# A change to a kernel

A Trainium2 kernel in Tile. Each change is traced through the code before it is run; then its result is given, and at the end why.

## The inputs

From the reference program:

~~~python
D_MODEL = 1024
BATCH = 1
SEQ = 512
DEPTH = 1
D_FF = 2816
HEAD_DIM = 64
NSA_HEADS = 8
NSA_KV_GROUPS = 2
NSA_HPG = NSA_HEADS // NSA_KV_GROUPS
CMP_BLOCK = 32
CMP_STRIDE = 16
CMP_HIDDEN = 256
SEL_BLOCK = 64
SEL_TOP_N = 16
SEL_Q_BLOCK = 64
WINDOW = 512
WIN_Q_BLOCK = 128
FOX_HEADS = 8
FOX_Q_BLOCK = 128
MEM_LEN = 256
MEM_HEADS = 4
MEM_HEAD_DIM = D_MODEL // MEM_HEADS
NUM_BUCKETS = 32
MAX_DISTANCE = 128
RMS_EPS = 1e-6
NEG_INF = -1e30
FORCE_BONUS = 1e4
NSA_Q = NSA_HEADS * HEAD_DIM
NSA_KV = NSA_KV_GROUPS * HEAD_DIM
FOX_W = FOX_HEADS * HEAD_DIM
IN_SPLITS = (NSA_Q, NSA_KV, NSA_KV, NSA_KV, NSA_KV, NSA_KV, NSA_KV, 3 * NSA_HEADS,
             FOX_W, FOX_W, FOX_W, FOX_HEADS, D_MODEL, D_MODEL)
IN_WIDTH = NSA_Q + 6 * NSA_KV + 3 * NSA_HEADS + 3 * FOX_W + FOX_HEADS + 2 * D_MODEL
DEPTH_2 = 2
N_HEADS = 16
N_KV_HEADS = 4
GROUP = N_HEADS // N_KV_HEADS
ATTN_WIDTH = N_HEADS * HEAD_DIM
KV_WIDTH = N_KV_HEADS * HEAD_DIM
WINDOW_2 = 128
BLOCK = 128
def setup_inputs(seed=0):
    out = dict(first_inputs(seed))
    for name, value in second_inputs(seed + 1).items():
        if name != "x":
            out[name + "_2"] = value
    return out
def setup_inputs(seed=0):
    import zlib
    import numpy as np
    out = dict(_drawn_inputs(seed))
    spreads = {}
    factors = {'ffn1_norm': 6.493,
     'mix_norm': 6.283,
     'cmp_pos_k': 5.714,
     'mem_q_norm': 8.0,
     'mem_kv_norm': 8.0,
     'ffn2_norm': 7.308,
     'norm_g_2': 2.905,
     'attn_sinks_2': 8.0}
    for name, (base, spread) in spreads.items():
        noise = np.random.default_rng([zlib.crc32(name.encode()), seed]).standard_normal(out[name].shape)
        drawn = base * np.exp(spread * noise) if base else spread * noise
        out[name] = __import__('jax').numpy.asarray(drawn.astype(out[name].dtype))
    for name, factor in factors.items():
        out[name] = (out[name] * factor).astype(out[name].dtype)
    return out
~~~

## The kernel

This version passes the check below. Parts that the changes do not touch are left out, as marked.

~~~python
import math
from contextlib import ExitStack
import numpy as np
import concourse.bass as bass
import concourse.tile as tile
from concourse import mybir
from concourse._compat import with_exitstack
F32 = mybir.dt.float32
F32R = mybir.dt.float32r
BF16 = mybir.dt.bfloat16
AF = mybir.ActivationFunctionType
OP = mybir.AluOpType
AX = mybir.AxisListType
P = 128
S = 512
DM = 1024
KD = DM // P
FF = 2816
NF = FF // P
HD = 64
ML = 256
# ... lines 22 to 32 left out
def tile_net(ctx: ExitStack, tc: tile.TileContext, A: dict, out: bass.AP):
    nc = tc.nc
    ctx.enter_context(tc.manual_schedule(engines={mybir.EngineType.PE}))
    pool = ctx.enter_context(tc.tile_pool(name="keep", bufs=1))
    wp = ctx.enter_context(tc.tile_pool(name="w", bufs=3))
    tp = ctx.enter_context(tc.tile_pool(name="tmp", bufs=2))
# ... lines 39 to 41 left out
    def nm(s):
        uid[0] += 1
        return f"{s}_{uid[0]}"
    def area(name, side="left"):
        return tc.tile_pool(name=nm(name), bufs=1, side=side, reuse_waits="tile")
    def bank(tag):
        return ps.tile([P, 512], F32, tag=tag, bufs=2, name=nm(tag))
    def mmb():
        return bank("mm")
    def scb():
        return bank("sc")
    def trb():
        return bank("tr")
    def pvb():
        return bank("pv")
    def tmp(dt=F32):
        return tp.tile([P, S], dt, tag="t", bufs=5, name=nm("t"))
    def small(w, tag):
        return tp.tile([P, w], F32, tag=tag, bufs=4, name=nm(tag))
    def copy(o, i, scale=1.0):
        return nc.scalar.activation(o, i, AF.Copy, scale=scale)
    def low(o, i, h, eng=None):
        (eng or nc.vector).tensor_sub(o, i, h.bitcast(F32))
    def split(oh, ol, t, scale=None):
        if scale is None:
            copy(oh, t)
            low(ol, t, oh)
        else:
            copy(oh, t, scale)
            nc.vector.scalar_tensor_tensor(ol, t, scale, oh.bitcast(F32),
                                           op0=OP.mult, op1=OP.subtract)
# ... lines 73 to 85 left out
    def weights(src, n=DM, out=None, cuts=1):
        raw = wp.tile([P, DM], F32, tag="wr", name=nm("wr"))
        hi, lo = out or (wp.tile([P, DM], F32R, tag="wh", name=nm("wh")),
                         wp.tile([P, DM], F32R, tag="wl", name=nm("wl")))
        for z in range(cuts):
            c = slice(n * z // cuts, n * (z + 1) // cuts)
            nc.sync.dma_start(raw[:, c], src[:, c])
            last_high[0] = copy(hi[:, c], raw[:, c])
            low(lo[:, c], raw[:, c], hi[:, c])
        return hi, lo
    def three(o, sh, sl, mh, ml, start, stop):
        nc.tensor.matmul(o, sh, mh, start=start, stop=False)
        nc.tensor.matmul(o, sh, ml, start=False, stop=False)
        nc.tensor.matmul(o, sl, mh, start=False, stop=stop)
    def gemm_steps(o, src, kts, mh, ml, m=P, ws=None):
        base = 0
        while base < kts:
            n = min(KD, kts - base)
            hi, lo = ws or weights(src[:, base * m : (base + n) * m], n * m)
            ws = None
            for k in range(n):
                c = slice(k * m, (k + 1) * m)
                three(o, hi[:, c], lo[:, c], mh[base + k], ml[base + k],
                      base + k == 0, base + k == kts - 1)
                yield
            base += n
    def gemm(*args, **kw):
        for _ in gemm_steps(*args, **kw):
            pass
    def drain(steps):
        for _ in steps:
            pass
    def advance(steps, n):
        for _ in range(n):
            next(steps)
    class Backlog:
        def __init__(self):
            self.jobs = []
        def add(self, steps, n):
            self.jobs.append([steps, n])
            return self.jobs[-1]
        def left(self):
            return sum(j[1] for j in self.jobs)
        def fill(self, n):
            while n > 0 and self.jobs:
                job = self.jobs[0]
# ... lines 132 to 135 left out
                if job[1] == 0:
                    for _ in job[0]:
                        pass
                    self.jobs.pop(0)
        def need(self, job):
            while job in self.jobs:
                self.fill(1)
    class Unit:
        def __init__(self, scores, turns, products, needs=(), later=0):
            self.scores, self.turns, self.products = scores, turns, products
            self.needs, self.later = needs, later
    def run(units, backlog, tail=6, lag=2, look=2, hold=1):
        slots = sum(len(u.scores) for u in units) + tail
        at = 0
        starts = []
        for u in units:
            starts.append((at, u))
            at += len(u.scores)
        turns = []
        products = []
        slot = 0
        rate = 0.0
        def one_slot(score):
# ... lines 159 to 162 left out
            rate += backlog.left() / max(1, slots - slot)
            half = 2 * int(rate) // 3
            backlog.fill(half)
            if score:
                score()
            if turns and turns[0][0] <= slot:
                _, t, p = turns.pop(0)
                t()
                if p:
                    products.append((slot + hold, p))
            backlog.fill(int(rate) - half)
            rate -= int(rate)
            if products and products[0][0] <= slot:
                products.pop(0)[1]()
        for u in units:
# ... lines 178 to 180 left out
            for t, p in zip(u.turns, u.products):
                turns.append((slot + lag + u.later - 1, t, p))
        while turns or products:
            one_slot(None)
            slot += 1
    def square_in(acc, t, first, last=False, scale=1.0):
        n = t.shape[-1]
        if first:
            nc.scalar.activation(acc, t, AF.Square, scale=scale)
        else:
            q = tmp()
            nc.scalar.activation(q[:, :n], t, AF.Square, scale=scale)
            (nc.vector if last else nc.gpsimd).tensor_add(acc, acc, q[:, :n])
    def rstd_from(v, r):
        n = v.shape[-1]
        lg = tmp()
        nc.scalar.activation(lg[:, :n], v, AF.Ln)
        refined(lg[:, :n], v, r)
    def refined(lg, v, r):
        n = v.shape[-1]
        r0 = tmp()
        nc.scalar.activation(r0[:, :n], lg, AF.Exp, scale=-0.5)
        q = tmp()
        nc.vector.tensor_mul(q[:, :n], r0[:, :n], r0[:, :n])
        nc.vector.scalar_tensor_tensor(q[:, :n], q[:, :n], -0.5, v, op0=OP.mult, op1=OP.mult)
        nc.vector.scalar_tensor_tensor(r, q[:, :n], 1.5, r0[:, :n], op0=OP.add, op1=OP.mult)
    def pieces(acc):
        n = acc.shape[-1]
        ah = tmp(F32R)[:, :n]
        al = tmp(F32R)[:, :n]
        split(ah, al, acc)
        return ah, al
    def total(acc):
# ... lines 214 to 217 left out
        b = scb()
# ... lines 219 to 221 left out
    def rstd(acc, r):
        b = total(acc)
        n = b.shape[-1]
        v = tmp()
        nc.vector.tensor_scalar(v[:, :n], b, 1.0 / DM, EPS, op0=OP.mult, op1=OP.add)
        rstd_from(v[:, :n], r)
    def new_acc():
        return tp.tile([P, S], F32, tag="acc", bufs=2, name=nm("acc"))
    def new_rstd():
        return tp.tile([P, S], F32, tag="rstd", bufs=3, name=nm("rstd"))
    def prep_tile(k, t, gain_col, acc):
        split(xh[k], xl[k], t, gain_col)
        square_in(acc, t, k == 0, k == KD - 1)
    cur = [A["xT"]]
    def residual(body, next_tile):
        nacc = new_acc()
        nxt = dr.tile([DM, S], F32, name=nm("xd"))
        for m in range(KD):
            t = tp.tile([P, S], F32, tag="xs", bufs=3, name=nm("xs"))
            nc.sync.dma_start(t, cur[0][P * m : P * (m + 1), :])
            body(m, t)
            next_tile(m, t, nacc)
            nc.scalar.dma_start(nxt[P * m : P * (m + 1), :], t)
        cur[0] = nxt
        return nacc
    def out_project(src, yh, yl, next_tile, scale=None):
        def body(m, t):
            b = mmb()
            gemm(b, src[m], len(yh), yh, yl)
            if scale is not None:
                nc.vector.scalar_tensor_tensor(t, t, scale[0](m), scale[1], op0=OP.mult,
                                               op1=OP.mult)
            nc.vector.tensor_add(t, t, b)
        return residual(body, next_tile)
    def columns(r, col, n):
        b = trb()
# ... lines 258 to 261 left out
    def token_major_steps(src, col, toks, sh, sl, dst, before=None, early=False):
        banks = [pvb() for _ in range(toks // 2)]
        for q in range(2):
            hi, lo = weights(src[q])
            if before and early and q:
                before()
            for t in range(toks):
                b = banks[t // 2][:, 256 * (t % 2) : 256 * (t % 2) + 256]
                tk = slice(t * P, (t + 1) * P)
                for k4 in range(4):
                    k = 4 * q + k4
                    c = slice(k4 * 256, k4 * 256 + 256)
                    first = k == 0 and t % 2 == 0
                    last = k == KD - 1 and t % 2 == 1
                    mm = nc.tensor.matmul
                    mm(b, sh[k][:, tk], hi[:, c], start=first, stop=False, skip_group_check=True)
                    mm(b, sh[k][:, tk], lo[:, c], start=False, stop=False, skip_group_check=True)
                    mm(b, sl[k][:, tk], hi[:, c], start=False, stop=last, skip_group_check=True)
                    yield
                if q and t % 2:
                    if before and not early and t == 1:
                        before()
                    for z in (t - 1, t):
                        dst(z, banks[z // 2][:, 256 * (z % 2) : 256 * (z % 2) + 256],
                            col[:, z : z + 1])
    def token_major(*args):
        for _ in token_major_steps(*args):
            pass
    def store_v(vt, heads):
        def dst(t, b, col):
            split(vt[:, t, heads[0] : heads[1], 0, :], vt[:, t, heads[0] : heads[1], 1, :],
                  b.rearrange("p (h d) -> p h d", d=HD), col)
# ... lines 294 to 321 stand in the diff
                        for steps in both:
                            advance(steps, 1)
                    for steps in both:
                        drain(steps)
                    held.append((f, pg, pu))
                    continue
                steps = gemm_steps(pg, wgu[f, 0], KD, xh, xl)
                if f == hold:
                    advance(steps, 4)
                    rstd(acc, r)
                    for h in held:
                        up_gate(*h)
                drain(steps)
# ... lines 335 to 351 stand in the diff
            def go():
                if i == 0:
                    st["p"] = pp.tile([P, 1280], F32, tag="P", bufs=2, name=nm("P"))
                    st["nmx"] = small(4, "nmx")
                    st["sm"] = small(4, "sm")
                q, kd, kl = qk()
                pr, nmx, sm = st["p"], st["nmx"], st["sm"]
                n = P * (i + 1)
                b = scb()
                c = slice(P * i, P * (i + 1))
                nc.tensor.matmul(b[:, :n], q[:, c], kd[:, :n], start=True, stop=False)
                nc.tensor.matmul(b[:, :n], q[:, c], kl[:, :n], start=False, stop=not diag)
                if diag:
                    nc.tensor.matmul(b[:, P * i : n], ident_bf, cmask_bf, start=False, stop=True)
                sc = pp.tile([P, S], F32, tag="S", bufs=2, name=nm("S"))
                nc.vector.tensor_tensor_reduce(
                    out=sc[:, :n], in0=b[:, :n], in1=bias(i), op0=OP.add, op1=OP.min,
# ... lines 369 to 372 left out
                if i % 2:
                    g = slice(i - 1, i + 1)
# ... lines 375 to 377 left out
                    for z in (i - 1, i):
                        w = pr[:, OFF[z] : OFF[z] + P * (z + 1)]
                        nc.gpsimd.tensor_scalar(w, w, sm[:, z : z + 1], 1.0, op0=OP.mult,
                                                op1=OP.mult)
            return go
        def turn(j):
            def go():
                pr = st["p"]
                b = trb()
# ... lines 387 to 390 left out
                ph = pp.tile([P, S], F32R, tag="ph", bufs=3, name=nm("ph"))
                pl = tp.tile([P, S], F32R, tag="xs", bufs=3, name=nm("pl"))
                split(ph[:, :n], pl[:, :n], b[:, :n])
                st[j] = ph[:, :n], pl[:, :n]
            return go
        def product(j):
            def go():
                acc_b = open_acc() if j == 0 else open_acc.bank[0]
                ph, pl = st[j]
                nc.tensor.matmul(acc_b[:, P * j :], v(j), ph, start=first and j == 0, stop=False)
                nc.tensor.matmul(acc_b[:, P * j :], v(j), pl, start=False,
                                 stop=last and j == NQ - 1)
                if j == NQ - 1 and close_acc:
                    close_acc(acc_b)
            return go
        n4 = range(NQ)
        return Unit([score(i) for i in n4], [turn(j) for j in n4], [product(j) for j in n4], needs)
    class Accumulator:
        def __init__(self, lead=None):
            self.bank = [None]
            self.lead = lead
        def __call__(self):
            if self.bank[0] is None:
                self.bank[0] = pvb()
                if self.lead:
                    self.lead(self.bank[0])
            return self.bank[0]
    def fold(acc_b, o, e):
# ... lines 419 to 436 stand in the diff
        nc.sync.dma_start(rep, rb.unsqueeze(1).to_broadcast([8, P, 640]))
    def forget(gf, bfc):
        fx = tmp()
        nc.vector.tensor_scalar(fx[0:8, :], gf[0:8, :], bfc, None, op0=OP.add)
        ab = tmp()
        nc.scalar.activation(ab[0:8, :], fx[0:8, :], AF.Abs)
        nc.scalar.activation(ab[0:8, :], ab[0:8, :], AF.Exp, scale=-1.0)
        nc.scalar.activation(ab[0:8, :], ab[0:8, :], AF.Ln, bias=ones[0:8, 0:1])
        nc.vector.scalar_tensor_tensor(fx[0:8, :], fx[0:8, :], 0.0, ab[0:8, :],
                                       op0=OP.min, op1=OP.subtract)
        on8 = tmp()
        nc.vector.memset(on8[0:8, :], 1.0)
        cs = tmp()
        nc.vector.tensor_tensor_scan(cs[0:8, :], on8[0:8, :], fx[0:8, :], 0.0,
                                     op0=OP.mult, op1=OP.add)
        nc.vector.tensor_scalar(cs[0:8, :], cs[0:8, :], -1.0, None, op0=OP.mult)
        cdram = dr.tile([8, S], F32, name="cdram")
        nc.sync.dma_start(cdram, cs[0:8, :])
        return cdram
    def blocks(cp, t, which):
        pos = cp.tile([P, 2, 16], F32, name=nm("pos"))
        nc.sync.dma_start(pos, A["cpos"][which])
        st = cp.tile([P, DM], F32, name=nm("st"))
# ... lines 460 to 462 left out
        for par in range(2):
            for g in range(2):
                for hf in range(2):
                    nc.gpsimd.tensor_tensor(
# ... lines 467 to 470 left out
                        op=OP.add)
        return st
    def compress_steps(mp, sb, which, kch, kcl, vcb, tails):
        b = mmb()
        for q in range(4):
            hi, lo = weights(A["cw1"][which, q])
            for k in range(4):
                c = slice(P * k, P * k + P)
                d = slice(256 * k, 256 * k + 256)
                nc.tensor.matmul(b[:, :256], sb[q][:, c], hi[:, d], start=q + k == 0, stop=False)
                nc.tensor.matmul(b[:, :256], sb[q][:, c], lo[:, d], start=False, stop=q + k == 6)
# ... lines 482 to 484 left out
        cub = tmp()[0:64, :256]
        copy(cub, b[64:128, :256])
        nc.vector.tensor_add(u, b[0:64, :256], cub)
        nc.vector.tensor_mul(cub, u, u)
        nc.vector.tensor_scalar(cub, cub, 0.044715, 1.0, op0=OP.mult, op1=OP.add)
        nc.vector.tensor_mul(cub, cub, u)
        nc.scalar.activation(cub, cub, AF.Tanh, scale=math.sqrt(2.0 / math.pi))
        nc.vector.scalar_tensor_tensor(u, cub, 1.0, u, op0=OP.add, op1=OP.mult)
        def head():
            bt = trb()
# ... lines 495 to 497 left out
            nc.vector.tensor_scalar(hT[:, :P], bt[:, :P], 0.5, None, op0=OP.mult)
            nc.sync.dma_start(w2[:, : 256 - P * which], A["cw2v" if which else "cw2k"])
        def tail():
            b2 = trb()
            if which == 0:
# ... lines 503 to 505 left out
                for g in range(2):
                    rw = slice(64 * g, 64 * g + 64)
                    c = slice(32 * g, 32 * g + 32)
                    copy(kch[:, g, g, :], b2[:, c])
                    low(kcl[rw, g, g, :], b2[rw, c], kch[rw, g, g, :])
            else:
# ... lines 512 to 514 left out
                for g in range(2):
                    rw = slice(32 * g, 32 * g + 32)
                    up = slice(64 + 32 * g, 64 + 32 * g + 32)
                    split(vcb[rw, g, 0, :], vcb[rw, g, 1, :], b2[rw, :64])
                    copy(vcb[up, g, :, :], vcb[rw, g, :, :].bitcast(F32))
        hw = mp.tile([P, S], F32, tag=("on0", "yf5")[which], name=nm("hw"))
        hT, w2 = hw[:, :P], hw[:, P : P + 256]
        tails.extend((head, tail))
    def mixer(acc, rep, next_tile, aside):
        with area("mix") as mp:
            ofh = [mp.tile([P, S], F32R, tag=f"of{k}", name=nm("ofh")) for k in range(4)]
            ofl = [mp.tile([P, S], F32R, tag=f"of{4 + k}", name=nm("ofl")) for k in range(4)]
            spare = [[(tp if t == "acc" else mp).tile([P, S], F32R, tag=t, bufs=1 + (t == "acc"),
# ... lines 528 to 544 left out
            def project_steps(slot, scale, form, *out):
                b = mmb()
                yield from gemm_steps(b, A["mfm"][slot], KD, xh, xl)
                t = tmp()
                if scale is None:
                    nc.vector.tensor_mul(t, b, r)
                else:
                    nc.vector.scalar_tensor_tensor(t, b, scale, r, op0=OP.mult, op1=OP.mult)
                form(*out, t)
            def gate_steps(slot, t):
                b = mmb()
                yield from gemm_steps(b, A["mfm"][slot], KD, xh, xl)
                nc.vector.tensor_mul(t, b, r)
                nc.scalar.activation(t, t, AF.Tanh, scale=0.5)
            def up_steps(t, src, oh, ol):
                b = mmb()
                yield from gemm_steps(b, src, 4, oh, ol)
                nc.vector.scalar_tensor_tensor(t, t, 1.0, b, op0=OP.add, op1=OP.mult)
# ... lines 563 to 565 left out
            def mixed(*jobs):
                for _ in range(KD):
                    for j in jobs:
                        next(j)
                        yield
                for j in jobs:
# ... lines 572 to 576 left out
            with area("fox") as fp:
                vf = fp.tile([P, NQ, 8, 2, HD], F32R, name="vf")
                with area("cmp") as cp:
                    bb = []
                    for which in range(2):
                        bb.append(mmb())
                        steps = gemm_steps(bb[which], A["mfm"][8 + which], KD, xh, xl)
                        if which == 1:
                            advance(steps, 4)
                            rstd(acc, r)
                        each(steps)
                    bg = trb()
                    raw = wp.tile([P, DM], F32, tag="wr", name=nm("wr"))
                    nc.sync.dma_start(raw[:, :256], A["mgf"])
                    wg = wp.tile([P, DM], F32R, tag="wh", name=nm("wh"))[:, :512]
                    wv = wg.rearrange("p (k z c) -> p k z c", z=2, c=32)
                    split(wv[:, :, 0, :], wv[:, :, 1, :],
                          raw[:, :256].rearrange("p (k c) -> p k c", c=32))
                    for k in range(KD):
                        c = slice(64 * k, 64 * k + 64)
                        nc.tensor.matmul(bg[0:64, :], wg[:, c], xh[k], start=k == 0, stop=False)
                        nc.tensor.matmul(bg[0:64, :], wg[:, c], xl[k], start=False,
                                         stop=k == KD - 1)
                    gf = tmp()
                    copy(gf[0:32, :], bg[32:64, :])
                    nc.vector.tensor_add(gf[0:32, :], bg[0:32, :], gf[0:32, :])
                    nc.vector.tensor_mul(gf[0:32, :], gf[0:32, :], r[0:32, :])
                    steps = token_major_steps(A["mvf"][0], rcol, NQ, xh, xl, store_v(vf, (0, 4)),
# ... lines 605 to 608 left out
                    for which in range(2):
                        t = tmp()
                        nc.vector.tensor_mul(t, bb[which], r)
                        sts.append(blocks(cp, t, which))
                    bt = trb()
# ... lines 614 to 618 left out
                    nc.vector.tensor_scalar(gates, gates, 0.5, 0.5, op0=OP.mult, op1=OP.add)
                    each(token_major_steps(A["mvf"][1], rcol, NQ, xh, xl, store_v(vf, (4, 8))))
                    for st, parts in zip(sts, spare):
                        for q in range(4):
                            t = st[:, 256 * q : 256 * q + 256].rearrange("p (k c) -> p k c", c=64)
                            hl = parts[q].rearrange("p (k z c) -> p k z c", z=2, c=64)
                            tc.keep_in_program_order(
                                nc.scalar.activation(hl[:, :, 0, :], t, AF.Copy))
                            low(hl[:, :, 1, :], t, hl[:, :, 0, :])
                with area("foxq") as xp, area("att") as ap:
# ... lines 629 to 668 left out
            with area("nsa") as np_, area("att") as ap:
                on += [mp.tile([P, S], F32, tag=f"on{k}", name=nm("on")) for k in range(4)]
# ... lines 671 to 675 left out
                def side_steps(m):
                    sgs.append(mp.tile([P, S], F32, tag=f"of{m}", name=nm("sg")))
# ... lines 678 to 723 left out
    def fox_units(p, xp, ap, qk, vf, ofh, ofl, needs):
        res = {}
        units = []
        for e in range(2):
            h = 2 * p + e
            def close(acc_b, e=e):
                if e == 0:
                    res["o"] = xp.tile([P, S], F32, tag="o", bufs=1, name=nm("o"))
                fold(acc_b, res["o"], e)
                if e == 1:
                    split(ofh[p], ofl[p], res["o"])
# ... lines 735 to 755 left out
    def nsa_units(np_, ap, p, st, ks, vsw, kch, kcl, vcb, gates, valid, o, needs):
# ... lines 757 to 799 left out
        for e in range(2):
            h = 4 * e + p
            def lead(acc_b, e=e):
                vc = pair_cols(vcb[:, e])
                nc.tensor.matmul(acc_b, vc, st["ph"], start=True, stop=False)
# ... lines 805 to 813 left out
    def mem_tokens(late):
        kp = late.enter_context(area("memkv", "right"))
        mh = [kp.tile([P, ML], F32R, name=nm("mh")) for _ in range(KD)]
        ml = [kp.tile([P, ML], F32R, name=nm("ml")) for _ in range(KD)]
# ... lines 818 to 834 left out
    def mem_attention(acc, mem, late, next_tile):
        mh, ml, mr, mcol = mem
        with area("mem") as mp:
# ... lines 838 to 854 left out
            with area("memq") as mq:
                oh = [mq.tile([P, S], F32R, name=nm("oh")) for _ in range(KD)]
# ... lines 857 to 859 left out
                def query_steps(h, k, qk, mid=None):
                    hi, lo = (mq.tile([P, S], F32R, tag=f"q{k}{z}", bufs=2, name=nm("q"))
# ... lines 862 to 889 left out
    def mem_unit(mp, h, qk, kh, kl, vh, vl, oh, ol, needs):
        st = {}
# ... lines 892 to 920 left out
        def turn(j):
            def go():
# ... lines 923 to 926 left out
                ph = mp.tile([P, S], F32R, tag="ph", bufs=2, name=nm("ph"))
                pl = mp.tile([P, S], F32R, tag="pl", bufs=2, name=nm("pl"))
# ... lines 929 to 943 left out
    def attn2(acc1, accg, next_tile):
        with area("swa") as mp:
# ... lines 946 to 954 left out
            r1 = new_rstd()
# ... lines 956 to 1004 left out
            late = []
            for m in range(KD):
                t2, j4 = divmod(m, 4)
# ... lines 1008 to 1017 left out
                for e in range(2):
                    kv = 2 * t2 + e
                    hq = kv * 4 + j4
                    def close(acc_b, e=e, m=m, st=st):
                        if e == 0:
                            st["t"] = mp.tile([P, S], F32, tag="o", bufs=4, name=nm("o"))
                        fold(acc_b, st["t"], e)
                        if e == 1:
                            st["o"] = st["t"]
                            combine(m, st)
# ... lines 1028 to 1039 left out
    def swa_unit(mp, qs, kd, kl, e, band, nsk, v, close, needs):
        st = {}
        def score(i2):
            def go():
# ... lines 1044 to 1050 left out
                for z in range(2):
                    i = 2 * i2 + z
                    lo = 0 if i else P
# ... lines 1054 to 1058 left out
                for z in range(2):
                    i = 2 * i2 + z
                    lo = 0 if i else P
# ... lines 1062 to 1074 left out
                for z in range(2):
                    i = 2 * i2 + z
                    lo = 0 if i else P
# ... lines 1078 to 1080 left out
        def turn(j2):
            def go():
# ... lines 1083 to 1085 left out
                for z in range(2):
                    j = 2 * j2 + z
                    for i in range(j, min(j + 2, NQ)):
                        src = pr[:, i, P:] if i == j else pr[:, i, :P]
                        c = 256 * z + P * (i - j)
                        nc.tensor.transpose(b[:, c : c + P], src, ident)
                ph = mp.tile([P, S], F32R, tag="ph", bufs=3, name=nm("ph"))
                pl = mp.tile([P, S], F32R, tag="pl", bufs=3, name=nm("pl"))
# ... lines 1094 to 1096 left out
        def product(j2):
            def go():
# ... lines 1099 to 1101 left out
                for z in range(2):
                    j = 2 * j2 + z
                    w = min(256, S - P * j)
                    for s, src in enumerate(st[j2]):
                        nc.tensor.matmul(acc_b[:, P * j : P * j + w], v(j),
                                         src[:, 256 * z : 256 * z + w],
                                         start=j == 0 and s == 0, stop=j == 3 and s == 1,
                                         skip_group_check=True)
                if j2 == 1:
                    close(acc_b)
            return go
        return Unit([score(0), score(1)], [turn(0), turn(1)], [product(0), product(1)], needs)
    def pool_layer(acc):
        with area("pool") as mp:
            yh = [mp.tile([P, S], F32R, name=nm("yh")) for _ in range(KD)]
            yl = [mp.tile([P, S], F32R, name=nm("yl")) for _ in range(KD)]
            with area("mixes") as up:
                rc = up.tile([P, 4, 16], F32, name="rc")
                nc.sync.dma_start(rc, A["c_rcount"])
                r = new_rstd()
                ws = []
                for g in range(4):
                    windows(up, g, r, rc, acc, yh, yl, ws)
            final(yh, yl, ws)
    def windows(up, g, r, rc, acc, yh, yl, ws):
        w = 2 << g
        ph = []
        pl = []
        zt = []
        bb = []
        for k in range(2):
            bb.append(mmb())
            steps = gemm_steps(bb[k], A["pin"][2 * g + k], KD, xh, xl)
            if g == 0 and k == 1:
                advance(steps, 4)
                rstd(acc, r)
            for _ in steps:
                pass
        for k in range(2):
            u = up.tile([P, S], F32, tag="u", bufs=2, name=nm("u"))
            nc.vector.tensor_mul(u, bb[k], r)
            c = u
            step = 1
            while step < w:
                nx = tmp()
# ... lines 1147 to 1150 left out
            p = up.tile([P, S], F32, tag="p", bufs=2, name=nm("p"))
            nc.vector.scalar_tensor_tensor(p[:, w:], c[:, w:], 1.0 / w, u[:, w:], op0=OP.mult,
# ... lines 1153 to 1155 left out
            ph.append(up.tile([P, S], F32R, tag=f"ph{k}", bufs=2, name=nm("ph")))
            pl.append(up.tile([P, S], F32R, tag=f"pl{k}", bufs=2, name=nm("pl")))
            split(ph[k], pl[k], p)
        for k in range(2):
            b = trb()
            gemm(b, A["pin"][8 + 2 * g + k], KD, xh, xl)
            z = up.tile([P, S], F32, tag=f"z{k}", bufs=2, name=nm("z"))
            nc.vector.tensor_mul(z, b, r)
            nc.scalar.activation(z, z, AF.Silu)
            zt.append(z)
        hi, lo = weights(A["pmix"][g], 512)
        if g == 3:
            ws += [weights(A["pout"][m]) for m in range(3)]
        for m in range(2):
            b = pvb()
            for k in range(2):
                c = slice((2 * m + k) * P, (2 * m + k + 1) * P)
                three(b, hi[:, c], lo[:, c], ph[k], pl[k], k == 0, k == 1)
            t = tmp()
            nc.vector.scalar_tensor_tensor(t, b, gcol("pscale", 2 * g + m), zt[m], op0=OP.mult,
                                           op1=OP.mult)
            split(yh[2 * g + m], yl[2 * g + m], t)
    def final(yh, yl, ws):
        with area("out") as op:
            for m in range(3, KD):
                ws.append(weights(A["pout"][m], out=(op.tile([P, DM], F32R, name=nm("oh")),
                                                     op.tile([P, DM], F32R, name=nm("ol")))))
            eps = op.tile([P, 1], F32, name="eps")
            nc.vector.memset(eps, EPS)
            def scaled(hf, r, xg, t7=None):
                tk = slice(256 * hf, 256 * hf + 256)
                for j in range(4):
                    for z in range(2):
                        m = 2 * j + z
                        if t7 is not None and m == KD - 1:
                            nc.vector.scalar_tensor_tensor(xg[j][:, z, :], t7, gcol("final2", m),
                                                           r, op0=OP.mult, op1=OP.mult)
# ... lines 1193 to 1197 left out
            for hf in range(2):
                tk = slice(256 * hf, 256 * hf + 256)
                ys = [y[:, tk] for y in yh], [y[:, tk] for y in yl]
                xg = []
                acc = new_acc()[:, :256]
                lead = []
                if hf == 0:
                    lead = [(mmb()[:, :256], m) for m in range(2)]
                    lead = [(b, gemm_steps(b, A["pout"][m], KD, *ys, ws=ws[m])) for b, m in lead]
                    for _, steps in lead:
                        advance(steps, KD - 2)
                for m in range(KD):
                    t = tp.tile([P, 256], F32, tag="xs", bufs=3, name=nm("xs"))
                    nc.sync.dma_start(t, cur[0][P * m : P * (m + 1), tk])
                    if m < len(lead):
                        b, steps = lead[m]
                    else:
                        b = mmb()[:, :256]
                        steps = gemm_steps(b, A["pout"][m], KD, *ys, ws=ws[m])
                    if hf == 1 and m == KD - 1:
                        advance(steps, KD - 2)
                        sb = scb()[:, :256]
# ... lines 1220 to 1223 left out
                    if hf == 1 and m == KD - 1:
                        q = tmp()[:, :256]
# ... lines 1226 to 1229 left out
                    if m % 2 == 0:
                        xg.append(op.tile([P, 2, 256], F32, tag=f"xg{m // 2}", bufs=1 + (m < 4),
                                          name=nm("xg")))
                    copy(xg[m // 2][:, m % 2, :], t, gcol("final2", m))
                    if hf == 1 and m == 2:
                        r = new_rstd()[:, :256]
                        rstd(first, r)
                        scaled(0, r, xg0)
                if hf == 0:
                    first, xg0 = pieces(acc), xg
            lg = tmp()[:, :256]
            nc.scalar.activation(lg, sb, AF.Ln, scale=1.0 / DM, bias=eps)
            v = tmp()[:, :256]
            nc.vector.tensor_scalar(v, sb, 1.0 / DM, EPS, op0=OP.mult, op1=OP.add)
# ... lines 1244 to 1246 left out
    xh = [pool.tile([P, S], F32R, name=f"xh{k}") for k in range(KD)]
    xl = [pool.tile([P, S], F32R, name=f"xl{k}") for k in range(KD)]
    gains = pool.tile([P, len(GAINS) * KD + KD], F32, name="gains")
    nc.scalar.dma_start(gains[:, : len(GAINS) * KD], A["gains"])
    def gcol(n, k):
        c = GAINS.index(n) * KD + k
        return gains[:, c : c + 1]
# ... lines 1254 to 1257 left out
    copy(ones_r, ones)
    ident_bf = pool.tile([P, P], BF16, name="ident_bf")
    cmask_bf = pool.tile([P, P], BF16, name="cmask_bf")
    begun = ExitStack()
    xp0 = begun.enter_context(area("x0", "right"))
    with area("w0") as wp0:
        warm = wp0.tile([P, S], BF16, name="warm")
        nc.vector.memset(warm, 0.0)
        wb = pvb()
        for _ in range(WARM):
            nc.tensor.matmul(wb, warm[:, :P], warm, start=True, stop=True)
        x0 = [xp0.tile([P, S], F32, name=f"x0{k}") for k in range(KD)]
        raw = [wp0.tile([P, DM], F32, name=f"w0{i}") for i in range(2)]
        ws = [(wp.tile([P, DM], F32R, tag="wh", name=nm("wh")),
               wp.tile([P, DM], F32R, tag="wl", name=nm("wl"))) for _ in range(2)]
        keep = tc.keep_in_program_order
        def begin(hi, lo, raw, src, gain=1.0):
            keep(nc.sync.dma_start(raw, src))
            last = keep(copy(hi, raw, gain))
            keep(nc.vector.scalar_tensor_tensor(lo, raw, gain, hi.bitcast(F32), op0=OP.mult,
                                                op1=OP.subtract))
            return last
        def token_tile(k):
            return begin(xh[k], xl[k], x0[k], A["xT"][P * k : P * (k + 1), :], gcol("ffn1", k))
        cuts = [slice(0, 256), slice(256, 512), slice(512, 1024)]
        token_tile(0)
        for z, c in enumerate(cuts):
            for i in range(2):
                begin(ws[i][0][:, c], ws[i][1][:, c], raw[i][:, c], A["f1gu"][0, i][:, c])
            for k in ((1,), (2, 3), (4, 5, 6, 7))[z]:
                token_tile(k)
    c0 = len(GAINS) * KD
    nc.vector.tensor_mul(gains[:, c0:], gains[:, GAINS.index("final") * KD :][:, :KD],
                         gains[:, GAINS.index("attn") * KD :][:, :KD])
    rep = dr.tile([8, P, 640], F32, name="rep")
    def first_acc(behind):
        acc = new_acc()
        with tc.issue_after(behind.ins):
            for k in range(KD):
                square_in(acc, x0[k], k == 0, True)
        begun.close()
        nc.sync.dma_start(ident, A["c_ident"])
        nc.vector.tensor_copy(ident_bf, ident)
        cm = tmp()
        nc.sync.dma_start(cm[:, :P], A["c_causal"])
# ... lines 1303 to 1309 stand in the diff
        acc = mem_attention(acc, next(tokens), late,
                            lambda m, t, a: prep_tile(m, t, gcol("ffn2", m), a))
    accg = []
    def prep_two(m, t, a):
        if m == 0:
            accg.append(new_acc())
# ... lines 1316 to 1322 stand in the diff
    k, n = w.shape
    return w.reshape(k // P, P, n // m, m).transpose(2, 1, 0, 3).reshape(n // m, P, (k // P) * m)
def _halves(w):
    k, n = w.shape
    return w.reshape(2, 4, P, n).transpose(0, 2, 1, 3).reshape(2, P, 4 * n)
def _bucket(dist):
    n = np.maximum(dist, 0)
    exact = 16
    nf = np.maximum(n, 1).astype(np.float32)
    large = exact + (np.log(nf / np.float32(exact)) / np.float32(math.log(128 / exact))
                     * np.float32(16)).astype(np.int32)
    large = np.minimum(large, 31)
    return np.where(n < exact, n, large)
def _constants():
    c = {}
    i = np.arange(P)
    c["c_ident"] = np.eye(P, dtype=np.float32)
# ... lines 1340 to 1346 left out
    c["c_onehot"] = (np.arange(33)[:, None] == row[None, :]).astype(np.float32)
# ... lines 1348 to 1351 left out
def _layout(a):
# ... lines 1353 to 1359 left out
    for f, n in (("f1", "ffn1"), ("f2", "ffn2")):
# ... lines 1361 to 1375 left out
    for n in ("cmp_pos_k", "cmp_pos_v"):
        q = a[n][0].reshape(16, 2, HD).transpose(2, 1, 0)
        pos.append(np.concatenate([q, q], axis=0))
    d["cpos"] = np.stack(pos)
    d["cw1"] = np.stack([
        a[n][0].reshape(4, 4, P, 256).transpose(0, 2, 1, 3).reshape(4, P, DM)
# ... lines 1382 to 1389 left out
    d["mk"] = _tiles(a["mem_w_kv"][0][:, :DM])
    d["mv"] = np.stack([_halves(a["mem_w_kv"][0][:, DM + 256 * c : DM + 256 * c + 256])
# ... lines 1392 to 1407 left out
def kernel(**inputs):
# ... lines 1409 to 1413 left out
    for name, v in d.items():
        arrays[f"in_{name}_dram"] = v
        args[name] = nc.dram_tensor(f"in_{name}_dram", v.shape, mybir.dt.from_np(v.dtype),
                                    kind="ExternalInput").ap()
    out = nc.dram_tensor("out_0_dram", (DM, S), F32, kind="ExternalOutput").ap()
# ... lines 1419 to 1423 left out
~~~

## The check

Each version is built for the chip and then run in the instruction-level simulator with its race detector on. The run must end, and the outputs must be finite and agree with the reference within bounds. A version can fail by a data race, a semaphore race, a deadlock, NaN or inf, wrong values, a read of memory that it has not written, or a refusal by the build. The simulator fills memory that was never written with NaN and refuses most reads of bytes that still belong to an earlier tile. Tile gives a tile its slot at its first write; tiles of one tag take their slots in the order in which the code first writes them, while other ready work may be reordered; a deadlock over slots is found when the kernel is built.

## Change 1, to the kernel above

~~~diff
--- before.py
+++ after.py
@@ -294,28 +294,124 @@
         return dst
     def pair_cols(t):
         return t.rearrange("p a d -> p (a d)")
-    def ffn(wgu, wd, acc, next_tile, ws=(), aside=None):
-        with area("ffn") as fp:
-            hh = [fp.tile([P, S], F32R, name=nm("hh")) for _ in range(NF)]
-            hl = [fp.tile([P, S], F32R, name=nm("hl")) for _ in range(NF)]
+    def products(jobs):
+        for o, (hi, lo), at, forms, start, stop in jobs:
+            for k in range(4):
+                c = slice(at + k * P, at + (k + 1) * P)
+                mh, ml = forms(k)
+                for z, (w, x) in enumerate(((hi, mh), (hi, ml), (lo, mh))):
+                    nc.tensor.matmul(o, w[:, c], x, start=start and k + z == 0,
+                                     stop=stop and k == 3 and z == 2, skip_group_check=True)
+    class Halves:
+        def __init__(self, up, gain):
+            self.t = {n: [[up.tile([P, 256], F32R, name=nm(n)) for _ in range(2)]
+                          for _ in range(4)] for n in ("t3", "t2", "t4")}
+            self.first = [up.tile([P, 256], F32, name=nm("t1")) for _ in range(4)]
+            for k in range(4):
+                ab = []
+                for m in (k, k + 4):
+                    x = tp.tile([P, S], F32, tag="xs", bufs=3, name=nm("xs"))
+                    nc.sync.dma_start(x, cur[0][P * m : P * (m + 1), :])
+                    copy(x, x, gcol(gain, m))
+                    ab.append(x)
+                a, b = ab
+                one, two = slice(0, 256), slice(256, 512)
+                u, v = self.first[k], tmp()
+                t = tmp()
+                nc.vector.tensor_sub(u, a[:, one], a[:, two])
+                nc.vector.tensor_sub(v[:, one], a[:, two], b[:, two])
+                nc.vector.tensor_add(t[:, one], b[:, two], u)
+                nc.vector.tensor_sub(v[:, two], b[:, one], t[:, one])
+                split(*self.t["t3"][k], v[:, one])
+                split(*self.t["t2"][k], t[:, one])
+                split(*self.t["t4"][k], v[:, two])
+        def finish(self):
+            for k in range(4):
+                split(xh[k][:, 256:], xl[k][:, 256:], self.first[k])
+        def raw(self, j, l):
+            c = slice(256 * l, 256 * l + 256)
+            return lambda k: (xh[4 * j + k][:, c], xl[4 * j + k][:, c])
+        def __getitem__(self, n):
+            return self.raw(0, 1) if n == "t1" else lambda k: self.t[n][k]
+    def seven(up, rp, src, f, x, ba, bb):
+        wide = lambda n, tag, bufs: up.tile([P, DM], F32R, tag=tag, bufs=bufs, name=nm(n))
+        r1 = wp.tile([P, DM], F32, tag="wr", name=nm("wr"))
+        r2 = rp.tile([P, DM], F32, tag="r2", bufs=2, name=nm("r2"))
+        nc.sync.dma_start(r1, src[f])
+        nc.sync.dma_start(r2, src[f + 1])
+        one, two = slice(0, 512), slice(512, 1024)
+        w1 = [wp.tile([P, DM], F32R, tag=n, name=nm(n)) for n in ("wh", "wl")]
+        w22 = [up.tile([P, 512], F32R, tag=n, bufs=2, name=nm(n)) for n in ("h22", "l22")]
+        for (hi, lo), raw, w in ((w1, r1, src[f]), (w22, r2[:, two], src[f + 1][:, two])):
+            copy(hi, raw)
+            copy(lo, raw, -1.0)
+            nc.gpsimd.dma_start(lo, w, accum_op=OP.add)
+        nc.vector.tensor_add(r2[:, two], r2[:, one], r2[:, two])
+        nc.vector.tensor_add(r2[:, one], r2[:, one], r1[:, one])
+        nc.vector.tensor_add(r1[:, one], r1[:, one], r2[:, two])
+        nc.vector.tensor_add(r1[:, two], r1[:, two], r1[:, one])
+        p12 = [wp.tile([P, DM], F32R, tag=n, name=nm(n)) for n in ("wh", "wl")]
+        p34 = [up.tile([P, DM], F32R, tag=n, bufs=2, name=nm(n)) for n in ("ph", "pl")]
+        split(*p12, r2)
+        split(*p34, r1)
+        left, right = slice(0, 256), slice(256, 512)
+        products([(ba[:, left], w1, 0, x.raw(0, 0), True, False),
+                  (ba[:, right], p12, 0, x["t3"], False, True)])
+        ea = tmp()
+        copy(ea, ba)
+        products([(bb[:, left], p34, 0, x["t2"], True, False),
+                  (bb[:, right], p12, 512, x["t1"], False, True)])
+        ut = tmp()
+        nc.vector.tensor_sub(ut, ea, bb)
+        products([(ba[:, left], w1, 512, x.raw(1, 0), False, False),
+                  (ba[:, right], w22, 0, x["t4"], False, True),
+                  (bb[:, right], p34, 512, x.raw(1, 1), False, True)])
+        return ut
+    def four(ba, bb, ut, o1, o2):
+        left, right = slice(0, 256), slice(256, 512)
+        nc.vector.tensor_add(o1[:, right], bb[:, right], ut[:, left])
+        nc.vector.tensor_sub(o2[:, left], ba[:, right], ut[:, left])
+        nc.vector.tensor_sub(o2[:, right], ut[:, right], ut[:, left])
+    def ffn(wgu, wd, acc, next_tile, gain, ws=(), aside=None):
+        lead = 4
+        half = (lead + NF) // 2
+        left, right = slice(0, 256), slice(256, 512)
+        hold = 2 if ws else 1
+        extra = aside() if aside else iter(())
+        hx, hh, hl = {}, [], []
+        def halves(pl, fs):
+            for f in fs:
+                h, l = (pl.tile([P, S], F32R, name=nm("h")) for _ in range(2))
+                split(h, l, hx[f])
+                hh.append(h)
+                hl.append(l)
+        with area("late") as lp:
+            first = [[lp.tile([P, S], F32R, name=nm("h")) for _ in range(2)]
+                     for _ in range(1, lead)]
             r = new_rstd()
+            first.insert(0, [tp.tile([P, S], F32R, tag="rstd", bufs=3, name=nm("h"))
+                             for _ in range(2)])
+            ahead = ExitStack()
+            for f in range(half, NF):
+                hx[f] = lp.tile([P, S], F32, name=nm("hx"))
+            ap = ahead.enter_context(area("ahead"))
+            for f in range(lead, half):
+                hx[f] = ap.tile([P, S], F32, name=nm("hx"))
             def up_gate(f, pg, pu):
                 a = tmp()
                 nc.vector.tensor_mul(a, pg, r)
                 nc.scalar.activation(a, a, AF.Silu)
                 h = tmp()
                 nc.vector.tensor_mul(h, a, pu)
-                split(hh[f], hl[f], h)
-            extra = aside(fp) if aside else iter(())
+                split(*first[f], h)
+                hh.append(first[f][0])
+                hl.append(first[f][1])
+            forms = ExitStack()
             held = []
-            hold = 2 if ws else 1
-            for f in range(NF):
-                if f in (NF - 4, NF - 2):
+            for f in range(lead):
+                if f in (1, 3):
                     next(extra, None)
-                if f < 2:
-                    pg, pu = mmb(), trb()
-                else:
-                    pg, pu = (pvb(), pvb()) if f == hold else (mmb(), trb())
+                pg, pu = (pvb(), pvb()) if f == hold == 2 else (mmb(), trb())
                 if ws and f == 0:
                     both = [gemm_steps(b, None, KD, xh, xl, ws=w) for b, w in zip((pg, pu), ws)]
                     for _ in range(KD):
@@ -335,17 +431,59 @@
                 gemm(pu, wgu[f, 1], KD, xh, xl)
                 if f < hold:
                     held.append((f, pg, pu))
+                else:
+                    up_gate(f, pg, pu)
+                if f == 1:
                     if ws:
                         acc = acc(last_high[0])
-                else:
-                    up_gate(f, pg, pu)
-            def body(m, t):
-                pd = mmb()
-                gemm(pd, wd[m], NF, hh, hl)
-                u = tmp()
-                nc.vector.scalar_tensor_tensor(u, pd, 0.5, r, op0=OP.mult, op1=OP.mult)
-                nc.vector.tensor_add(t, t, u)
-            return residual(body, next_tile)
+                    rp = forms.enter_context(area("raw", "right"))
+                    up = forms.enter_context(area("up", "right"))
+                    x = Halves(up, gain)
+            x.finish()
+            for f in range(lead, NF, 2):
+                ba, bb = mmb(), trb()
+                ut = seven(up, rp, wgu[:, 0], f, x, ba, bb)
+                g1, g2 = (tp.tile([P, S], F32, tag="xs", bufs=3, name=nm("g")) for _ in range(2))
+                nc.vector.tensor_mul(g1[:, left], ba[:, left], r[:, left])
+                four(ba, bb, ut, g1, g2)
+                nc.vector.tensor_mul(g1[:, right], g1[:, right], r[:, right])
+                nc.vector.tensor_mul(g2, g2, r)
+                nc.scalar.activation(g1, g1, AF.Silu)
+                nc.scalar.activation(g2, g2, AF.Silu)
+                ba, bb = scb(), pvb()
+                ut = seven(up, rp, wgu[:, 1], f, x, ba, bb)
+                h1, h2 = hx[f], hx[f + 1]
+                nc.vector.tensor_mul(h1[:, left], ba[:, left], g1[:, left])
+                four(ba, bb, ut, h1, h2)
+                nc.vector.tensor_mul(h1[:, right], h1[:, right], g1[:, right])
+                nc.vector.tensor_mul(h2, h2, g2)
+            forms.close()
+            with area("one", "right") as p1:
+                halves(p1, range(lead, half))
+                ahead.close()
+                p2 = ahead.enter_context(area("two"))
+                halves(p2, range(half, NF))
+                two = []
+                def body(m, t):
+                    if m == 0:
+                        two.extend(mmb() for _ in range(2))
+                        steps = [gemm_steps(b, wd[z], NF, hh, hl) for z, b in enumerate(two)]
+                        for n in (4, 4, KD, NF - 2 * KD):
+                            for st in steps:
+                                advance(st, n)
+                        for st in steps:
+                            drain(st)
+                    if m < 2:
+                        pd = two[m]
+                    else:
+                        pd = mmb()
+                        gemm(pd, wd[m], NF, hh, hl)
+                    u = tmp()
+                    nc.vector.scalar_tensor_tensor(u, pd, 0.5, r, op0=OP.mult, op1=OP.mult)
+                    nc.vector.tensor_add(t, t, u)
+                nacc = residual(body, next_tile)
+                ahead.close()
+            return nacc
     def causal_unit(pp, qk, bias, diag, coef, v, first, last, open_acc, close_acc, needs=()):
         st = {}
         def score(i):
@@ -419,18 +557,18 @@
         t = tmp()
         copy(t[0:64, :], acc_b[64:128, :])
         nc.vector.tensor_add(o[64 * e : 64 * e + 64, :], acc_b[0:64, :], t[0:64, :])
-    def bias_rows(fp):
-        tbl = fp.tile([33, 8], F32, name="tbl")
+    def bias_rows():
+        tbl = tp.tile([33, 8], F32, tag="tbl", bufs=1, name="tbl")
         nc.vector.memset(tbl[32:33, :], NEG)
         nc.sync.dma_start(tbl[0:32, :], A["rel"])
-        hot = fp.tile([33, 640], F32, name="hot")
-        nc.sync.dma_start(hot, A["c_onehot"])
+        hot = [new_acc()[:33, :320] for _ in range(2)]
+        for z in range(2):
+            nc.sync.dma_start(hot[z], A["c_onehot"][:, 320 * z : 320 * z + 320])
         yield
         rb = dr.tile([8, 640], F32, name="rb")
         for z in range(2):
-            oh = hot[:, 320 * z : 320 * z + 320]
             b = scb()
-            nc.tensor.matmul(b[0:8, :320], tbl, oh, start=True, stop=True)
+            nc.tensor.matmul(b[0:8, :320], tbl, hot[z], start=True, stop=True)
             sb = tmp()
             nc.vector.tensor_copy(sb[0:8, :320], b[0:8, :320])
             nc.sync.dma_start(rb[:, 320 * z : 320 * z + 320], sb[0:8, :320])
@@ -1303,7 +1441,7 @@
         nc.vector.tensor_copy(cmask_bf, cm[:, :P])
         return acc
     acc = ffn(A["f1gu"], A["f1d"], first_acc,
-              lambda m, t, a: prep_tile(m, t, gcol("mix", m), a), ws=ws, aside=bias_rows)
+              lambda m, t, a: prep_tile(m, t, gcol("mix", m), a), "ffn1", ws=ws, aside=bias_rows)
     with ExitStack() as late:
         tokens = mem_tokens(late)
         acc = mixer(acc, rep, lambda m, t, a: prep_tile(m, t, gcol("memq", m), a), tokens)
@@ -1316,7 +1454,7 @@
         split(xh[m], xl[m], t, gains[:, c0 + m : c0 + m + 1])
         square_in(a, t, m == 0, m == KD - 1)
         square_in(accg[0], t, m == 0, m == KD - 1, gcol("final", m))
-    acc = ffn(A["f2gu"], A["f2d"], acc, prep_two)
+    acc = ffn(A["f2gu"], A["f2d"], acc, prep_two, "ffn2")
     acc = attn2(acc, accg[0], lambda m, t, a: prep_tile(m, t, gcol("pool", m), a))
     pool_layer(acc)
 def _tiles(w, m=P):
~~~

### Trace

1. Hunks in order.
 - Hunk 1 adds `products`, `Halves`, `seven` and `four`, a seven-product 2x2 block scheme over pairs of `f`. It rewrites `ffn` with `lead = 4` and `half = 13`. Areas "late", "ahead" and "two" go on the left; "raw", "up" and "one" go on the right. It uses tags `wr`, `wh`, `wl`, `xs`, `rstd`, `t` and banks mm, tr, sc, pv.
 - Hunk 2 finishes the `ffn` body: `acc(last_high[0])` moves under `if f == 1`, followed by the pair loop and the down projection.
 - Hunk 3 changes `bias_rows`: `tbl` goes to `tp`, and `hot` becomes two `new_acc()` tiles, tag `acc`, bufs 2.
 - Hunks 4 and 5 pass the gain names.

2. Is the block algebra right? Call the weights A11, A12 (`r1`) and A21, A22 (`r2`), and the tokens B11 to B22.
 - The adds leave r2two = A21+A22 = S, r2one = A21+A11, r1one = A11+S and r1two = A12+A11+S.
 - The forms are t1 = B11-B12, t3 = B12-B22, t2 = B22+t1 and t4 = B21-t2.
 - `ut` left is A11·B11 - (A11+S)·t2, and `ut` right is (A21+A11)·t3 - S·t1.
 - `o1` right is S·t1 + (A12+A11+S)·B22 + ut left, which reduces to A12·B22 + A11·B12.
 - `o2` left is (A21+A11)·t3 + A22·t4 - ut left. With t3+t2 = B11 it reduces to A21·B11 + A22·B21.
 - `o2` right is ut right - ut left, which is A21·B12 + A22·B22.
 All four blocks are correct.

3. Are the written-bits right with two groups in one bank? In `ba`, left issues with `start=True` on k = 0, z = 0 only, and right issues with `start=False`. The Trainium skill's PSUM page says the first clears the bits of the whole bank, and later groups on disjoint columns overwrite where their bits are clear. Right's first pass therefore overwrites, and the later `w1, 512` and `w22` products add. `bb` has the same shape. Closed by `start=start and k + z == 0`.

4. Are the raw operands still there? `w22` is copied from `r2[:, two]` before the adds overwrite it, and Tile orders that write after the read. `lo` starts as minus the rounded value and `nc.gpsimd.dma_start(lo, w, accum_op=OP.add)` adds the original. Accumulate and cast both belong to the GpSimd queue according to the skill's DMA page, so the engine is legal. `finish` overwrites `xh[0..3][:, 256:]` with t1. The only later readers of those columns are `x["t1"]`; `raw(0,0)`, `raw(1,0)` and `raw(1,1)` lie elsewhere. Sound.

5. Gains and sources: `Halves` reads `cur[0]`, which is `A["xT"]` with "ffn1" the first time and the `nxt` of the memory residual with "ffn2" the second. Both match what `xh` was made from.

6. Tag `rstd`, 3 slots: `r`, then two tiles for `first[0]`. `r` is written in `rstd(acc, r)`, before `up_gate(0, ...)` writes the others. Nothing printed in `ffn` asks for a fourth.

7. Areas: `begun.close()` inside `first_acc` pops x0 from the right before "raw" and "up" open there. "ahead" closes before "two" opens on "late", so stack order holds. Pair-loop growth is 48 KiB left (12+18+18) plus 60 KiB right (8+52), against 88 KiB plus the `hot` tile before. The total cannot be formed, since some of the kept tiles stand in lines left out.

8. Tag `acc`, bufs 2, in the first `ffn`, where `ws` is set so `hold` = 2 and `aside` is `bias_rows`:
 - f = 0: `f in (1, 3)` is false. The two `both` gemms run, `held.append`, `continue`.
 - f = 1: `next(extra, None)` runs `bias_rows` to its `yield`. That makes `hot = [new_acc()[:33, :320] for _ in range(2)]` and writes both by `nc.sync.dma_start(hot[z], ...)`. These are the first two writes under the tag: slots 0 and 1. After the gemms, `acc = acc(last_high[0])` calls `first_acc`, whose `acc = new_acc()` is the third tile. `square_in(acc, x0[0], True, True)` is its first write, so it needs slot 0 back.
 - f = 2 == hold: `advance(steps, 4)` then `rstd(acc, r)`, which calls `total(acc)`, takes `scb()` and reads the sum.
 - f = 3: `next(extra, None)` resumes `bias_rows`, and only here does `nc.tensor.matmul(b[0:8, :320], tbl, hot[z], ...)` read `hot`.

9. Can slot 0 be released before f = 2 needs it? `hot[0]` is released after its last reader, the z = 0 matmul of f = 3. Could that matmul be moved ahead of the f = 2 work? The kernel sets `tc.manual_schedule(engines={mybir.EngineType.PE})`, which by its name keeps TensorE in the written order; gate matmuls at f = 2 and f = 3 stand in front as well.

10. If that reading of `manual_schedule` were too strong, is there another binding? The matmul's output is a `scb()` tile, tag `sc`. `total` takes a `scb()` tile at f = 2, earlier in the code. Tiles of one tag are first written in code order, so the `total` bank must be written before the `hot` bank. Writing the `total` bank needs `acc`. The lines of `total` that write it are left out, but `v` is computed from that bank as the sum of `acc`. The cycle stands either way: acc write → slot 0 → `hot[0]` matmul → after `total` → acc write.

11. Could `acc` be first written ahead of `hot`? `first_acc` is called at the bottom of f = 1, while the `hot` DMAs are issued at its top, so code order puts `acc` third. Before the change `hot` had its own tile in the ffn area, `fp.tile([33, 640], ...)`, and `acc` was the only user of its tag here. A third slot would be needed, and `bufs=2` denies it.

12. Remaining: the second `ffn` has no `aside`, so its `acc` meets no such contest. In the pair loop, banks alternate mm+tr and sc+pv with two slots each; each pair's readers come before the next request. No further fault found.

13. Weighing: the algebra, bank bits, gains and area order hold. The cycle over tag `acc` is fixed by code order and does not depend on timing. Slots are settled when the kernel is built, so it comes before any value is computed. The forecast is that the build will find a deadlock, with `acc` of the first `ffn` waiting for a slot held by `hot` until f = 3. A space refusal remains possible but cannot be summed.

Verdict before the run: it deadlocks (chance of passing: 5 in 100).

### Result

The version deadlocked.

~~~text
DeadlockException: Deadlock detected!
Tile acc_49_325 (needed by I-326, InstActivation from kernel.py::189) is waiting for a slot of tag 'acc' of pool 'tmp' (bufs=2); all of that tag's slots are held by acc_39_259, acc_40_260.
Tile xs_93_409 (needed by I-410, InstDMACopy from kernel.py::314) is waiting for a slot of tag 'xs' of pool 'tmp' (bufs=3); all of that tag's slots are held by xs_88_388, xs_89_391, xs_92_406.
Tile t_55_342 (needed by I-343, InstActivation from kernel.py::192) is waiting for a slot of tag 't' of pool 'tmp' (bufs=5); all of that tag's slots are held by t_50_327, t_51_330, t_52_333, t_53_336, t_54_339.
Tile wh_135_606 (needed by I-609, InstActivation from kernel.py::62) is waiting for a slot of tag 'wh' of pool 'w' (bufs=3); all of that tag's slots are held by wh_107_463, wh_121_525, wh_132_576.
Tile wr_171_900 (needed by I-902, InstDMACopy from kernel.py::340) is waiting for a slot of tag 'wr' of pool 'w' (bufs=3); all of that tag's slots are held by wr_134_605, wr_141_652, wr_157_778.
If the tiles on a line above must be live at the same time, raise bufs= for their tag or give some of them another tag.
  line 1557, in kernel: with tile.TileContext(nc) as tc:
~~~

## Trying a fix

Step 8 found it: `acc_49_325` is the sum of `first_acc`, while `acc_39_259` and `acc_40_260` are the two `hot` tiles, unread until f = 3. The matmuls must precede `first_acc`; a third slot would cost space and disagree with `spare`.

~~~diff
--- before.py
+++ after.py
@@ -410,5 +410,5 @@
             held = []
             for f in range(lead):
-                if f in (1, 3):
+                if f < 2:
                     next(extra, None)
                 pg, pu = (pvb(), pvb()) if f == hold == 2 else (mmb(), trb())
~~~

The `hot` loads now come at f = 0 and their matmuls at the head of f = 1, before `first_acc` and `total`. Both slots of `acc` come free without waiting for the sum, and no space is added. The waits on `t`, `xs`, `wh` and `wr` look like followers of this one. The remaining risk is a fault that the deadlock hid: the accumulating DMA into F32R, or the area turnover in the pair loop. Chance of passing: 66 in 100.

The patched version passed the check.

The pass confirms that reading `hot` before `first_acc` breaks the cycle at two slots and that the other waits were followers; it was not run on a chip. The patch cures the fault. It leaves a wait that the kernel before change 1 did not have: the first square waits for the z = 0 `hot` matmul, whose tile holds the slot. "The matmuls must precede `first_acc`" is too strong: by the code, loading `hot` after the sum's first write would also break the cycle.

## Why change 1 failed

The rule that decides is in the check's statement: a slot goes to a tile at its first write, and tiles of one tag are first written in code order. When all slots of the tag are held, the remaining reads and writes of at least one holder must therefore be able to run without the work that needs the waiting tile. Before the change, `hot` had its own tile in the ffn area, `fp.tile([33, 640], ...)`, so the sum found its tag free.

On a chip. The build stops while the instructions are being ordered, so no program exists and nothing reaches a chip.

The trace in hindsight. Step 8 decided it, and the message names exactly its holders and its waiter. One clause is false: step 9 puts gate matmuls at f = 3 in front of the `hot` matmul, but `next(extra, None)` stands at the top of f = 3, before that turn's gate matmuls; those of f = 2 do stand in front, so the verdict is unaffected. Step 9 also leaned on a reading of `manual_schedule` from its name, and step 10 rested on left-out lines of `total`, which it said. The open space sum of step 7 is settled, since the patched version differs in one line and builds. Its pass also supports steps 2 to 4 on the block algebra, the bank bits and the accumulating DMA, in the simulator.

To carry over. When a change adds tiles to a rotating tag or moves their first writes, list that tag's first writes in code order against bufs, and where they exceed it, check that at least one holder's remaining reads and writes are not bound to wait for work that needs the waiting tile.
